# A change to a kernel

A Trainium2 kernel in raw Bass. Each change is traced through the code before it is run; then its result is given, and at the end why.

## The inputs

From the reference program:

~~~python
D_MODEL = 1024
BATCH = 1
SEQ = 1024
DEPTH = 1
N_MEM = 256
D_MIX = D_MODEL
CHUNK = 128
GM_GROUPS = 4
GM_WIDTH = D_MIX // 2
GM_DIM = GM_WIDTH // GM_GROUPS
SB_WIDTH = D_MIX - GM_WIDTH
SB_HEADS = 8
SB_HEAD_DIM = SB_WIDTH // SB_HEADS
Q_BLOCK = 128
IN_COLS = 2 * GM_WIDTH + 3 * SB_WIDTH
X_HEADS = 4
X_HEAD_DIM = D_MODEL // X_HEADS
D_FF = 4 * D_MODEL
EPS = 1e-6
kernel_name = "hybrid_gmlp_stickbreaking_memxattn_block"
_drawn_inputs = setup_inputs
def setup_inputs(seed: int = 0) -> dict:
    key = jax.random.key(seed)
    ks = jax.random.split(key, 20)
    f32 = jnp.float32
    def nrm(k, shape, scale):
        return jax.random.normal(k, shape, f32) * scale
    def gain(k, shape):
        return 1.0 + 0.02 * jax.random.normal(k, shape, f32)
    L = DEPTH
    return {
        "x": jax.random.normal(ks[0], (BATCH, SEQ, D_MODEL), f32),
        "mem": jax.random.normal(ks[1], (BATCH, N_MEM, D_MODEL), f32),
        "norm_mix_g": gain(ks[2], (L, D_MODEL)),
        "w_in": nrm(ks[3], (L, D_MODEL, IN_COLS), D_MODEL ** -0.5),
        "gm_v_norm_g": gain(ks[4], (L, GM_WIDTH)),
        "w_spatial": nrm(ks[5], (L, GM_GROUPS, CHUNK, CHUNK), 0.5 * CHUNK ** -0.5),
        "b_spatial": 1.0 + 0.01 * jax.random.normal(ks[6], (L, GM_GROUPS, CHUNK), f32),
        "head_norm_g": gain(ks[7], (L, D_MIX)),
        "w_out": nrm(ks[8], (L, D_MIX, D_MODEL), D_MIX ** -0.5),
        "norm_cross_g": gain(ks[9], (L, D_MODEL)),
        "norm_mem_g": gain(ks[10], (L, D_MODEL)),
        "w_cq": nrm(ks[11], (L, D_MODEL, D_MODEL), D_MODEL ** -0.5),
        "w_ckv": nrm(ks[12], (L, D_MODEL, 2 * D_MODEL), D_MODEL ** -0.5),
        "w_co": nrm(ks[13], (L, D_MODEL, D_MODEL), D_MODEL ** -0.5),
        "norm_ffn_g": gain(ks[14], (L, D_MODEL)),
        "w_ff1": nrm(ks[15], (L, D_MODEL, D_FF), D_MODEL ** -0.5),
        "w_ff2": nrm(ks[16], (L, D_FF, D_MODEL), D_FF ** -0.5),
        "norm_final_g": gain(ks[17], (D_MODEL,)),
    }
def setup_inputs(seed=0):
    import zlib
    import numpy as np
    out = dict(_drawn_inputs(seed))
    spreads = {}
    factors = {'norm_mix_g': 3.179,
     'gm_v_norm_g': 8.0,
     'b_spatial': 8.0,
     'head_norm_g': 3.79,
     'norm_cross_g': 8.0,
     'norm_mem_g': 8.0,
     'norm_ffn_g': 3.796,
     'norm_final_g': 2.864}
    for name, (base, spread) in spreads.items():
        noise = np.random.default_rng([zlib.crc32(name.encode()), seed]).standard_normal(out[name].shape)
        drawn = base * np.exp(spread * noise) if base else spread * noise
        out[name] = __import__('jax').numpy.asarray(drawn.astype(out[name].dtype))
    for name, factor in factors.items():
        out[name] = (out[name] * factor).astype(out[name].dtype)
    return out
~~~

## The kernel

This version passes the check below. Parts that the changes do not touch are left out, as marked.

~~~python
import concourse.bass as bass
from concourse import mybir
from concourse.alu_op_type import AluOpType as ALU
import numpy as np
F32 = mybir.dt.float32
F32R = mybir.dt.float32r
ACT = mybir.ActivationFunctionType
AX = mybir.AxisListType
P = 128
D = 1024
SEQ = 1024
TB = SEQ // P
KC = D // P
HALF = 512
GROUPS = 4
HEADS = 8
HD = 64
PAIRS = HEADS // 2
# ... lines 19 to 29 left out
N_V = 0
N_QK = N_V + 8
N_GV = N_QK + 4 * PAIRS
N_U = N_GV + 8
N_OUT = N_U + 8
N_CQ = N_OUT + 16
N_CK = N_CQ + 16
N_CV = N_CK + 16
N_CO = N_CV + 16
N_FF = N_CO + 16
# ... lines 40 to 46 stand in the diff
    def counted(m):
        if N_QK <= m < N_GV or N_CQ <= m < N_CV or m >= N_FF:
            return m % 2 == 0
        return m % 8 < 7
    return sum(counted(m) for m in range(n + 1))
# ... lines 52 to 57 stand in the diff
    base = (nc.sbuf_base + 31) // 32 * 32
    A0 = base
    B0 = A0 + 64 * KB
    H0 = B0 + 64 * KB
    WS0 = H0 + 32 * KB
    RAW0 = WS0 + 32 * KB
    MISC0 = RAW0 + 8 * KB
    misc_at = [MISC0]
    def at(name, shape, dtype, offset):
        return nc.alloc_sbuf_tensor_at(name, shape, dtype, offset=offset)
    def misc(name, shape, dtype=F32):
        t = at(name, shape, dtype, misc_at[0])
        misc_at[0] += (4 * int(np.prod(shape[1:])) + 31) // 32 * 32
        return t
    AT_ = at("actA", [P, 2, KC, SEQ], F32R, A0)
    BT_ = at("actB", [P, 2, KC, SEQ], F32R, B0)
    XSA = at("stageA", [P, KC, SEQ], F32, A0 + 32 * KB)
# ... lines 75 to 80 stand in the diff
    M_W = [896, 1024]
    BE_W = [640, 768, 896, 1024]
    MBUF = at("one_minus_beta", [P, sum(M_W)], F32, B0 + 48 * KB)
    NEGM = at("causal_neg", [P, P], F32, B0 + 48 * KB + 4 * sum(M_W))
    A_T_EVEN = misc_at[0]
    ATR = [misc("a_T_even", [P, 2, 7 * P], F32R), at("a_T_odd", [P, 2, SEQ], F32R, B0 + 56 * KB)]
# ... lines 87 to 98 stand in the diff
    MEMT = BT_[:, :, :, 0:N_MEM]
    K2T = BT_[:, :, :, N_MEM:2 * N_MEM]
    BF = at("actB_f32", [P, 2, KC, SEQ], F32, B0)
    def v2_at(part, mb, c):
        return BT_[:, part, 2 * mb + c, HALF:SEQ]
    def pt_at(v, part, mb):
        return BT_[:, part, 4 + 2 * (v % 2) + mb, HALF:SEQ]
    HID = at("hid_T", [P, 2, 4, SEQ], F32R, A0)
# ... lines 107 to 113 left out
    CG = misc("gains", [P, 5, KC])
# ... lines 115 to 118 left out
    G_MIX, G_HEAD, G_CROSS, G_MEM, G_FFN = range(5)
    PS = nc.alloc_psum_tensor("ps", [P, 8, HALF], F32)
    def f32(ap):
        return ap.bitcast(F32)
    S = {}
    def sem(name):
        S[name] = nc.alloc_semaphore(name)
        return S[name]
    raw_in = [sem(f"raw_in{i}") for i in range(RAW_SLOTS)]
    w_hi = sem("w_hi")
    w_lo_pool = sem("w_lo_pool")
    w_lo_dve = sem("w_lo_dve")
    w_used = sem("w_used")
    const_in = sem("const_in")
    const_made = sem("const_made")
    x_in = [sem(f"x_in{t}") for t in range(TB)]
    class Norm:
        def __init__(self, name):
            self.squared = sem(name + "_squared")
            self.mean = sem(name + "_mean")
            self.rstd = sem(name + "_rstd")
            self.scaled = sem(name + "_scaled")
            self.turned = sem(name + "_turned")
            self.hi = sem(name + "_hi")
            self.lo = sem(name + "_lo")
    n_x, n_h1, n_mem, n_h2, n_fin = (Norm(n) for n in ("x", "h1", "mem", "h2", "fin"))
    v_done, v_hi, v_lo = sem("v_done"), sem("v_hi"), sem("v_lo")
    proj_done, qk_hi, qk_lo, qk_now = sem("proj_done"), sem("qk_hi"), sem("qk_lo"), sem("qk_now_ready")
    z_done, z_masked, sig, scanned, a_done = sem("z_done"), sem("z_masked"), sem("sig"), sem("scanned"), sem("a_done")
# ... lines 148 to 154 stand in the diff
    a_squared, a_summed, a_mean, a_rstd, a_scaled = (sem("a_" + n) for n in ("squared", "summed", "mean", "rstd", "scaled"))
    mt_turned, mt_hi, mt_lo = sem("mt_turned"), sem("mt_hi"), sem("mt_lo")
    x2_in = [sem(f"x_again{t}") for t in range(TB)]
    wout_done, wout_added = sem("wout_done"), sem("wout_added")
    q2_done, q2_hi, q2_lo = sem("q2_done"), sem("q2_hi"), sem("q2_lo")
    mem_in = sem("mem_in")
    k2_done, k2_hi, k2_lo = sem("k2_done"), sem("k2_hi"), sem("k2_lo")
    v2_done, v2_hi, v2_lo = sem("v2_done"), sem("v2_hi"), sem("v2_lo")
    xs_done, xs_max, xs_neg, xs_exp, xs_inv, xs_prob = (sem("xs_" + n) for n in ("done", "max", "neg", "exp", "inv", "prob"))
    xt_done, xt_hi, xt_lo, xo_done, xo_hi, xo_lo = (sem(n) for n in ("xt_done", "xt_hi", "xt_lo", "xo_done", "xo_hi", "xo_lo"))
    down_done, down_added = sem("down_done"), sem("down_added")
    ff1_done, ff_relu, ff_sq, hid_hi, hid_lo = (sem(n) for n in ("ff1_done", "ff_relu", "ff_sq", "hid_hi", "hid_lo"))
    gf_in, y_made, y_out = sem("gf_in"), sem("y_made"), sem("y_out")
    def wait_lo(eng, n, more=0):
        eng.wait_ge(w_lo_dve if lo_on_vector(n) else w_lo_pool, lo_count(n) + more)
    def tok(tb, n=1):
        return slice(tb * P, (tb + n) * P)
    def xs(stage, tb):
        return stage[:, :, tok(tb)]
    def split_hi(out, src, gain=None):
        if gain is None:
            return nc.scalar.activation(out, src, ACT.Copy)
        return nc.scalar.activation(out, src, ACT.Copy, scale=gain)
    def split_lo(out, src, hi, gain=None):
        if gain is None:
            return nc.vector.tensor_tensor(out, src, f32(hi), ALU.subtract)
        return nc.vector.scalar_tensor_tensor(out, src, gain, f32(hi), ALU.mult, ALU.subtract)
    def freed(n):
        if n < N_QK:
            return (w_used, used_count(n)) if n < 7 else (v_done, TB)
        if n < N_GV:
            pair, j = divmod(n - N_QK, 4)
            return (w_used, used_count(n)) if j % 2 == 0 else (proj_done, 4 * pair + j + 1)
        for first, done in ((N_GV, gv_done), (N_U, u_done), (N_OUT, wout_done), (N_OUT + 8, wout_done), (N_CO, down_done), (N_CO + 8, down_done)):
# ... lines 189 to 200 left out
        return (w_used, used_count(n)) if kh == 0 else (ff1_done, 4 + f + 1)
    def place_free(n):
        if n < WS_SLOTS:
            return None
        if n < N_QK + 4:
            return freed(n - 8)
# ... lines 207 to 224 stand in the diff
    def unit_of(w, kh, c):
        return w.rearrange("(k p) n -> p k n", p=P)[:, 4 * kh:4 * kh + 4, bass.ds(c, P)]
    block = nc.Block()
    with block:
        @block.sync
        def _(sp):
            def load(n, src, more=0, unit=False):
# ... lines 232 to 236 left out
                sp.dma_start(dst, src).then_inc(raw_in[n % 4], 16)
# ... lines 238 to 278 left out
        def _(pool):
# ... lines 280 to 287 left out
            def row_rstd(norm, tb, width=D, src=SS, dst=RS):
# ... lines 289 to 291 left out
                pool.tensor_tensor(dst[:, tb:tb + 1], dst[:, tb:tb + 1], NEGH[:, 0:1], ALU.pow).then_inc(norm.rstd, 1)
# ... lines 293 to 299 left out
            for j in range(4):
                weight_lo(pool, N_QK + j)
            def weigh(u, s):
                tb = s % TB
                w = (tb + 1) * P
# ... lines 305 to 323 stand in the diff
            def group_rstd(which, tb, n, width, summed, mean, rstd):
                pool.wait_ge(summed, tb + 1)
                s, r = ST[:, 0, which, tb, 0:n], ST[:, 1, which, tb, 0:n]
# ... lines 327 to 335 stand in the diff
                if tb == TB - 1:
                    for n in range(N_CQ, N_CQ + 2):
                        weight_lo(pool, n)
                row_rstd(n_h1, tb)
            for n in range(N_CQ + 2, N_CQ + 8):
                weight_lo(pool, n)
# ... lines 342 to 372 left out
        def _(act):
# ... lines 374 to 380 left out
            def evac_turned(norm, tb, dst, gain, count0=0):
                for b in range(2):
                    act.wait_ge(norm.turned, 2 * tb + b + 1)
                    for k in range(4 * b, 4 * b + 4):
                        last = split_hi(dst[:, 0, k, tok(tb)], PS[:, 2 + b, tok(k % 4)], CG[:, gain, k:k + 1])
# ... lines 386 to 407 left out
            for j in range(4):
                weight_hi(act, N_QK + j)
            evac_v(TB - 1)
            def evac_proj(j, i4, dst, bank):
                act.wait_ge(proj_done, i4 + j + 1)
# ... lines 413 to 418 stand in the diff
                    n = min(4, tb + 1 - 4 * g) * P
                    count = groups_before(s) + g + 1 + g24
                    act.wait_ge(t_done, count)
                    if g == 0 and not (isinstance(u, int) and u < 2):
                        act.wait_ge(pv_done, u - 1)
                    split_hi(ATR[tb % 2][:, 0, g * HALF:g * HALF + n], PS[:, 4 + g, 0:n]).then_inc(at_hi, 1)
            def sigmoids(u, s):
                tb = s % TB
                w = (tb + 1) * P
                z0 = 2 * (s % 2)
                m0, b0 = sum(M_W[:s % 2]), sum(BE_W[:s % 4])
                zp = PS[:, z0:z0 + 2, :].rearrange("p b n -> p (b n)")[:, 0:w]
                act.wait_ge(z_masked, u + 1)
                nc.scalar.activation(BEBUF[:, b0:b0 + w], zp, ACT.Sigmoid, scale=Z_SCALE).then_inc(sig, 1)
                if not (isinstance(u, int) and u < 2):
                    act.wait_ge(a_done, u - 1)
                nc.scalar.activation(MBUF[:, m0:m0 + w], zp, ACT.Sigmoid, scale=-Z_SCALE).then_inc(sig, 1)
            act.wait_ge(v_lo, TB)
            for u in range(4):
# ... lines 438 to 508 stand in the diff
            def evac_merged(i, tb, half):
                act.wait_ge(mt_turned, i + 1)
                for k in range(4):
                    last = split_hi(AT_[:, 0, 4 * half + k, tok(tb)], PS[:, 2 + i % 2, tok(k)],
                                    CG[:, G_HEAD, 4 * half + k:4 * half + k + 1])
# ... lines 514 to 528 stand in the diff
                square_a(tb)
            gelu_u(5)
            evac_merged(4, 4, 1)
            evac_merged(5, 0, 0)
            gelu_u(6)
# ... lines 534 to 692 left out
        def _(dve):
# ... lines 694 to 716 left out
            def lo_proj(j, i4, dst, bank):
                dve.wait_ge(qk_hi, i4 + j + 1)
                half = slice((j % 2) * HALF, (j % 2 + 1) * HALF)
                split_lo(dst[:, j // 2, 1, half], PS[:, bank, :], dst[:, j // 2, 0, half]).then_inc(qk_lo, 1)
            def take_qk(i, half):
                dve.wait_ge(z_done, 16 * i)
                dve.wait_ge(qk_lo, 4 * i + 4)
                t = slice(half * HALF, (half + 1) * HALF)
                nc.vector.tensor_copy(QKC[:, :, :, t], QKN[:, :, :, t]).then_inc(qk_now, 1)
            for j in range(4):
                lo_proj(j, 0, QKC, 4 + j)
            def scan(u, s):
                w = (s % TB + 1) * P
                m0 = sum(M_W[:s % 2])
                dve.wait_ge(sig, 2 * u + 2)
                m = MBUF[:, m0:m0 + w][:, ::-1]
                nc.vector.tensor_tensor_scan(m, m, m, 1.0, ALU.mult, ALU.bypass).then_inc(scanned, 1)
            def sum_o(u, s, head):
                dve.wait_ge(pv_done, u + 1)
                nc.vector.tensor_reduce(O[:, s % TB, bass.ds(head * HD, HD)], PS[:, 6, 0:2 * HD].rearrange("p (a d) -> p d a", a=2),
                                        AX.X, ALU.add).then_inc(o_done, 1)
            def lo_a(s, g24):
                tb = s % TB
                for g in range(1 if tb < 4 else 2):
                    n = min(4, tb + 1 - 4 * g) * P
                    dve.wait_ge(at_hi, groups_before(s) + g + 1 + g24)
                    keys = slice(g * HALF, g * HALF + n)
                    split_lo(ATR[tb % 2][:, 1, keys], PS[:, 4 + g, 0:n], ATR[tb % 2][:, 0, keys]).then_inc(at_lo, 1)
            def mask(u, s):
                tb = s % TB
                b, c = 2 * (s % 2) + tb // 4, (tb % 4) * P
                dve.wait_ge(z_done, u + 1)
                nc.vector.tensor_tensor(PS[:, b, c:c + P], PS[:, b, c:c + P], NEGM[:, :], ALU.add).then_inc(z_masked, 1)
            dve.wait_ge(const_made, 5)
            for u in range(5):
                if u >= 4:
                    lo_a(u - 4, 0)
# ... lines 754 to 783 stand in the diff
            def group_scale(which, tb, n, rstd, tile, done):
                dve.wait_ge(rstd, tb + 1)
# ... lines 786 to 807 stand in the diff
                    c = 4 * half + k
                    last = split_lo(AT_[:, 1, c, tok(tb)], PS[:, 2 + i % 2, tok(k)], AT_[:, 0, c, tok(tb)], CG[:, G_HEAD, c:c + 1])
                last.then_inc(mt_lo, 1)
            def gate(half, g):
                dve.wait_ge(mix_done, 4 * half + g + 1)
                dve.wait_ge(u_gelu, 4 * half + 4)
                u = U[:, 4 * half:4 * half + 4, tok(g)]
                nc.vector.scalar_tensor_tensor(u, PS[:, 4 + g, :].rearrange("p (c d) -> p c d", c=4), BSP[:, g:g + 1], u,
                                               ALU.add, ALU.mult).then_inc(gated, 1)
            def finish_a(half):
                for tb in range(4 * half, 4 * half + 4):
                    group_sum(a_squared, 2, tb, GROUPS, a_summed)
                    if tb > 4 * half:
# ... lines 821 to 827 stand in the diff
            lo_merged(4, 4, 1)
            lo_merged(5, 0, 0)
            lo_merged(6, 5, 1)
            lo_merged(7, 1, 0)
# ... lines 832 to 974 left out
        def _(pe):
            mm = nc.tensor.matmul
            def three(out, w_hi_, w_lo_, m_hi, m_lo, first, last, between=iter(())):
                mm(out, w_hi_, m_hi, start=first, stop=False)
                next(between, None)
                mm(out, w_hi_, m_lo, start=False, stop=False)
                next(between, None)
                return mm(out, w_lo_, m_hi, start=False, stop=last)
            def turn(chunk, bank, ks):
                for q, k in enumerate(ks):
                    last = nc.tensor.transpose(PS[:, bank, tok(q)], chunk(k), ident[:, :])
                return last
# ... lines 987 to 992 left out
            def token_major(src, tb, bank, n0, done, last_block):
                for k in range(KC):
                    if tb == 0:
                        wait_lo(pe, n0 + k)
                    last = three(PS[:, bank, :], src[:, 0, k, tok(tb)], src[:, 1, k, tok(tb)], WS[:, k, 0, :], WS[:, k, 1, :],
                                 k == 0, k == KC - 1)
                    if last_block and k < KC - 1:
                        last.then_inc(w_used, 1)
                last.then_inc(done, 1)
            def feature_major(src, bank, place, n0, more, cols, done, first_half, last_half):
                for k in range(KC):
# ... lines 1004 to 1007 left out
                    last = three(PS[:, bank, 0:width], w[:, 0, :], w[:, 1, :], src[:, 0, k, cols], src[:, 1, k, cols], k == 0, k == KC - 1)
                    if last_half and k == 3:
                        last.then_inc(w_used, 1)
                last.then_inc(done, 1)
# ... lines 1012 to 1015 left out
            for tb in range(TB):
                pe.wait_ge(n_x.lo, 2 * tb + 2)
                if tb >= 2:
                    pe.wait_ge(v_lo, tb - 1)
# ... lines 1020 to 1027 stand in the diff
                    if j % 2 == 0 and k % 4 == 0:
                        wait_lo(pe, N_QK + place, 4 * pair)
                    w = WS[:, place, :, tok(k % 4)]
                    last = three(PS[:, bank, :], w[:, 0, :], w[:, 1, :], AT_[:, 0, k, halves[j % 2]], AT_[:, 1, k, halves[j % 2]],
                                 k == 0, k == KC - 1, between)
                    if j % 2 == 1 and k == 3:
                        last.then_inc(w_used, 1)
# ... lines 1035 to 1046 stand in the diff
                rows = slice(HD * hh, HD * hh + HD)
                w = (tb + 1) * P
                for b in range(1 if w <= HALF else 2):
                    keys = slice(b * HALF, min(w, (b + 1) * HALF))
                    last = three(PS[:, 2 * (s % 2) + b, 0:keys.stop - keys.start],
                                 QKC[rows, 0, 0, tok(tb)], QKC[rows, 0, 1, tok(tb)], QKC[rows, 1, 0, keys], QKC[rows, 1, 1, keys], True, True, between)
                last.then_inc(z_done, 1)
            def turn_a(u, s, g24, between=iter(())):
# ... lines 1055 to 1057 left out
                for g in range(1 if tb < 4 else 2):
                    if not (isinstance(u, int) and u == 0) and g <= (s - 1) % TB // 4:
                        pe.wait_ge(at_lo, groups_before(s - 1) + g + 1 + g24)
                    for k in range(4 * g, min(4 * g + 4, tb + 1)):
                        next(between, None)
                        last = nc.tensor.transpose(PS[:, 4 + g, tok(k % 4)], BEBUF[:, b0 + k * P:b0 + (k + 1) * P], ident[:, :])
                    last.then_inc(t_done, 1)
            def values(u, s, g24, head):
                tb = s % TB
                if s:
                    pe.wait_ge(o_done, u)
                for sb in range(tb + 1):
                    if sb % 4 == 0:
                        pe.wait_ge(at_lo, groups_before(s) + sb // 4 + 1 + g24)
                    for part in range(2):
                        last = mm(PS[:, 6, 0:2 * HD], ATR[tb % 2][:, part, tok(sb)], VHL[:, sb, head, :],
                                  start=sb == 0 and part == 0, stop=sb == tb and part == 1)
                        if sb == tb and part == 1:
                            last.then_inc(pv_done, 1)
                        yield
            pe.wait_ge(v_lo, TB)
            for u in range(4):
# ... lines 1080 to 1114 stand in the diff
                merged_at[tb, half] = i
                if half == 1:
                    pe.wait_ge(os_scaled, tb + 1)
                else:
                    pe.wait_ge(a_scaled, tb + 1)
                if i >= 2:
                    pe.wait_ge(mt_lo, i - 1)
                else:
# ... lines 1123 to 1140 stand in the diff
                if tb == 4:
                    mix(0)
            mix(1)
            turn_merged(7, 1)
            turn_merged(3, 0)
            pe.wait_ge(u_gelu, TB)
# ... lines 1147 to 1296 left out
~~~

## The check

Each version is built for the chip and then run in the instruction-level simulator with its race detector on. The run must end, and the outputs must be finite and agree with the reference within bounds. A version can fail by a data race, a semaphore race, a deadlock, NaN or inf, wrong values, a read of memory that it has not written, or a refusal by the build. The simulator fills memory that was never written with NaN and refuses most reads of bytes that still belong to an earlier tile. The race detector takes semaphore waits and drains, with what follows from them, as order. Queue order serves between TensorE's matmuls and transposes, except in the row-tile case below; on another engine it does not order a compute instruction's write after an earlier compute instruction's read, whatever the distance. It also counts as data races, when nothing orders them, two engines on one PSUM bank and 32-partition quadrant, reads included; two matmuls from different row tiles of one tiling mode into one bank and quadrant; and two Pool instructions in which different Q7 cores both read or both write the same 16 partitions, the cores being counted from each operand's start partition. A wait on an engine's compute instruction covers its earlier compute instructions. Most reads of SBUF or PSUM bytes last written under another tensor's name are refused, padding included.

## Change 1, to the kernel above

~~~diff
--- before.py
+++ after.py
@@ -40,7 +40,7 @@
 RAW_SLOTS = 4
 WS_SLOTS = 8
 def lo_on_vector(n):
-    return N_GV + 4 <= n < N_CQ or N_CO + 8 <= n < N_FF or N_CK + 8 <= n < N_CO and n % 2 == 1
+    return N_U <= n < N_CQ or N_CO + 8 <= n < N_FF or N_CK + 8 <= n < N_CO and n % 2 == 1
 def lo_count(n):
     return sum(lo_on_vector(m) == lo_on_vector(n) for m in range(n + 1))
 def used_count(n):
@@ -52,6 +52,21 @@
 def groups_before(s):
     head, tb = divmod(s, TB)
     return head * 12 + (tb if tb < 4 else 4 + 2 * (tb - 4))
+PARTS = {0: ((1, 3), (1, 4)), 1: ((1, 5), (1, 6)), 2: ((1, 7),),
+         3: ((2, 0), (2, 1)), 4: ((2, 2), (2, 3)), 5: ((2, 4), (2, 5)), 6: ((2, 6), (2, 7)),
+         7: ((3, 0), (3, 1), (3, 2)), 8: ((3, 3), (3, 4), (3, 5)), 9: ((3, 6), (3, 7)),
+         11: ((0, 0), (0, 1)), 12: ((0, 2), (0, 3)), 13: ((0, 4), (0, 5)), 14: ((0, 6), (0, 7)), 15: ((1, 0), (1, 1), (1, 2))}
+EVACUATE = {2: 1, 6: 2, 9: 3, 14: 0}
+V_STEPS = (3, 3, 3, 3, 3, 2, 2, 1)
+V_START = 12
+def v_chunks(pair, t):
+    step = 16 * (pair - (PAIRS - 2)) + t - V_START
+    for tb, n in enumerate(V_STEPS):
+        if 0 <= step < n:
+            each = -(-KC // n)
+            return [(tb, k) for k in range(each * step, min(KC, each * (step + 1)))]
+        step -= n
+    return []
 def build(nc, x, mem, norm_mix_g, w_in, gm_v_norm_g, w_spatial, b_spatial, head_norm_g, w_out,
           norm_cross_g, norm_mem_g, w_cq, w_ckv, w_co, norm_ffn_g, w_ff1, w_ff2, norm_final_g, y):
     KB = 1024
@@ -75,6 +90,7 @@
     XSB = at("stageB", [P, KC, SEQ], F32, B0 + 32 * KB)
     H = at("h", [P, TB, D], F32, H0)
     WS = at("w_split", [P, WS_SLOTS, 2, HALF], F32R, WS0)
+    WGV = at("w_split_gv", [P, 4, 2, HALF], F32R, H0)
     RAW = at("w_raw", [P, RAW_SLOTS, HALF], F32, RAW0)
     VHL = at("v_parts", [P, TB, HEADS, 2 * HD], F32R, B0)
     O = at("attn_out", [P, TB, HALF], F32, B0 + 32 * KB)
@@ -87,12 +103,13 @@
     BEBUF = at("beta", [P, sum(BE_W)], F32, WS0 + 16 * KB)
     QKN = at("qk_next", [P, 2, 2, SEQ], F32R, H0)
     QKC = at("qk_now", [P, 2, 2, SEQ], F32R, H0 + 16 * KB)
-    VN = at("v_norm", [P, 2, TB, HALF], F32R, B0)
+    VN = at("v_norm", [P, TB, 2, HALF], F32R, B0)
+    GV = at("v_gelu", [P, TB, 2, HALF], F32, B0)[:, :, 0, :]
     U = at("u_gated", [P, TB, HALF], F32, B0 + 48 * KB)
     WT = at("w_spatial_T", [P, 2, GROUPS, P], F32R, H0 + 16 * KB)
     WSP = at("w_spatial_masked", [P, GROUPS, P], F32, H0 + 20 * KB)
     GB = at("v_gain", [P, HALF], F32, H0 + 22 * KB)
-    GV = at("gelu_v", [P, 2, HALF], F32, H0 + 24 * KB)
+    SQV = at("squares_v", [P, HALF], F32, H0 + 24 * KB)
     SQ = at("squares", [P, HALF], F32, H0 + 28 * KB)
     ST = at("stats", [P, 2, 3, TB, HEADS], F32, H0 + 30 * KB)
     XM = [at("mem_tile0", [P, KC, P], F32, A0 + 7 * 4 * KB), at("mem_tile1", [P, KC, P], F32, A0 + 32 * KB + 7 * 4 * KB)]
@@ -148,7 +165,7 @@
     t_done, at_hi, at_lo, pv_done, o_done = sem("t_done"), sem("at_hi"), sem("at_lo"), sem("pv_done"), sem("o_done")
     wsp_in, wsp_masked, wt_turned, wt_hi, wt_lo = (sem(n) for n in ("wsp_in", "wsp_masked", "wt_turned", "wt_hi", "wt_lo"))
     gb_in = sem("gb_in")
-    gv_done, gv_gelu, gv_squared, gv_summed, gv_mean, gv_rstd = (sem("gv_" + n) for n in ("done", "gelu", "squared", "summed", "mean", "rstd"))
+    gv_done, gv_copied, gv_gelu, gv_squared, gv_summed, gv_mean, gv_rstd = (sem("gv_" + n) for n in ("done", "copied", "gelu", "squared", "summed", "mean", "rstd"))
     gv_gained, gv_scaled, vn_hi, vn_lo = sem("gv_gained"), sem("gv_scaled"), sem("vn_hi"), sem("vn_lo")
     os_squared, os_summed, os_mean, os_rstd, os_scaled = (sem("o_" + n) for n in ("squared", "summed", "mean", "rstd", "scaled"))
     u_done, u_gelu, mix_done, gated = sem("u_done"), sem("u_gelu"), sem("mix_done"), sem("gated")
@@ -207,18 +224,23 @@
         if n < N_GV + 4:
             return freed(n - 4)
         if n < N_GV + 8:
+            return qk_now, 2 * (PAIRS - 1)
+        if N_U + 4 <= n < N_U + 8:
             return t_done, 24 * PAIRS
         return freed(n - 8)
+    def place_of(n):
+        if N_GV + 4 <= n < N_GV + 8:
+            return WGV[:, n - N_GV - 4]
+        return WS[:, n % 4 if N_QK <= n < N_GV else n % 8]
     def weight_hi(act, n):
         act.wait_ge(raw_in[n % 4], 16 * (n // 4 + 1))
         free = place_free(n)
         if free:
             act.wait_ge(*free)
-        split_hi(WS[:, n % 8 if not N_QK <= n < N_GV else n % 4, 0, :], RAW[:, n % 4, :]).then_inc(w_hi, 1)
+        split_hi(place_of(n)[:, 0, :], RAW[:, n % 4, :]).then_inc(w_hi, 1)
     def weight_lo(eng, n):
         eng.wait_ge(w_hi, n + 1)
-        place = n % 8 if not N_QK <= n < N_GV else n % 4
-        return eng.tensor_tensor(WS[:, place, 1, :], RAW[:, n % 4, :], f32(WS[:, place, 0, :]), ALU.subtract).then_inc(
+        return eng.tensor_tensor(place_of(n)[:, 1, :], RAW[:, n % 4, :], f32(place_of(n)[:, 0, :]), ALU.subtract).then_inc(
             w_lo_dve if lo_on_vector(n) else w_lo_pool, 1)
     def cols_of(w, k, c):
         return w[k * P:(k + 1) * P, c:c + HALF]
@@ -305,19 +327,21 @@
                 m0, b0 = sum(M_W[:s % 2]), sum(BE_W[:s % 4])
                 pool.wait_ge(scanned, u + 1)
                 pool.tensor_tensor(BEBUF[:, b0:b0 + w - 1], BEBUF[:, b0:b0 + w - 1], MBUF[:, m0 + 1:m0 + w], ALU.mult).then_inc(a_done, 1)
+            for j in range(4):
+                weight_lo(pool, N_QK + 4 + j)
             for u in range(1, 4):
                 weigh(u - 1, u - 1)
-            with pool.Fori(0, PAIRS - 1) as i:
+            with pool.Fori(0, PAIRS - 2) as i:
                 for t in range(16):
                     weigh(16 * i + 3 + t, (3 + t) % 16)
-                    if t < 2:
-                        for j in (2 * t, 2 * t + 1):
-                            pool.wait_ge(w_hi, N_QK + 4 + j + 1 + 4 * i)
+                    if t in (5, 12):
+                        for j in ((0, 1) if t == 5 else (2, 3)):
+                            pool.wait_ge(w_hi, N_QK + 8 + j + 1 + 4 * i)
                             pool.tensor_tensor(WS[:, j, 1, :], RAW[:, j, :], f32(WS[:, j, 0, :]), ALU.subtract).then_inc(w_lo_pool, 1)
-            for t in range(12 + 1):
-                weigh(16 * (PAIRS - 1) + 3 + t, (3 + t) % 16)
-                if t < 4:
-                    weight_lo(pool, N_GV + t)
+            for t in range(16 + 12 + 1):
+                weigh(16 * (PAIRS - 2) + 3 + t, (3 + t) % 16)
+                for k in {5: (0, 1), 11: (2, 3), 12: (4, 5), 13: (6, 7)}.get(t, ()):
+                    weight_lo(pool, N_GV + k)
             pool.wait_ge(wsp_in, 16)
             pool.affine_select(out=WSP[:, :, :], in_=WSP[:, :, :], compare_op=ALU.is_ge, fill=0.0, base=0,
                                pattern=[[0, GROUPS], [-1, P]], channel_multiplier=1).then_inc(wsp_masked, 1)
@@ -327,9 +351,15 @@
                 pool.tensor_scalar(r, s, 1.0 / width, EPS, ALU.mult, ALU.add).then_inc(mean, 1)
                 pool.wait_ge(mean, tb + 1)
                 pool.tensor_tensor(r, r, NEGH[:, 0:n], ALU.pow).then_inc(rstd, 1)
+            pool.wait_ge(gb_in, 16)
             for tb in range(TB):
                 group_rstd(1, tb, HEADS, HD, os_summed, os_mean, os_rstd)
                 group_rstd(0, tb, GROUPS, P, gv_summed, gv_mean, gv_rstd)
+                pool.tensor_tensor(GV[:, tb, :], GV[:, tb, :], GB[:, :], ALU.mult).then_inc(gv_gained, 1)
+                pool.wait_ge(os_rstd, tb + 1)
+                o = O[:, tb, :].rearrange("p (g d) -> p g d", g=HEADS)
+                r = ST[:, 1, 1, tb, 0:HEADS].rearrange("p (g a) -> p g a", a=1).to_broadcast([P, HEADS, HD])
+                pool.tensor_tensor(o, o, r, ALU.mult).then_inc(os_scaled, 1)
             for tb in range(TB):
                 group_rstd(2, tb, GROUPS, P, a_summed, a_mean, a_rstd)
             for tb in range(TB):
@@ -413,6 +443,8 @@
                 split_hi(dst[:, j // 2, 0, (j % 2) * HALF:(j % 2 + 1) * HALF], PS[:, bank, :]).then_inc(qk_hi, 1)
             for j in range(4):
                 evac_proj(j, 0, QKC, 4 + j)
+            for j in range(4):
+                weight_hi(act, N_QK + 4 + j)
             def attn_a_hi(u, s, g24):
                 tb = s % TB
                 for g in range(1 if tb < 4 else 2):
@@ -438,71 +470,59 @@
                 if u >= 3:
                     attn_a_hi(u - 3, u - 3, 0)
                 sigmoids(u, u)
-            with act.Fori(0, PAIRS - 1) as i:
+                if u == 2:
+                    evac_proj(0, 4, QKN, 7)
+            with act.Fori(0, PAIRS - 2) as i:
                 for t in range(16):
                     s = 1 + t
                     attn_a_hi(16 * i + s, s % 16, 24 * i + 24 * (s // 16))
-                    if t < 2:
-                        for j in (2 * t, 2 * t + 1):
-                            act.wait_ge(raw_in[j], 16 * (N_QK // 4 + 2) + 16 * i)
+                    if t in (4, 11):
+                        for j in ((0, 1) if t == 4 else (2, 3)):
+                            act.wait_ge(raw_in[j], 16 * (N_QK // 4 + 3) + 16 * i)
                             if j % 2 == 0:
-                                act.wait_ge(w_used, used_count(N_QK + j) + 2 * i)
+                                act.wait_ge(w_used, used_count(N_QK + 4 + j) + 2 * i)
                             else:
-                                act.wait_ge(proj_done, 4 * i + j + 1)
+                                act.wait_ge(proj_done, 4 * i + 4 + j + 1)
                             split_hi(WS[:, j, 0, :], RAW[:, j, :]).then_inc(w_hi, 1)
-                    if t in (2, 4, 7, 10):
-                        j = (2, 4, 7, 10).index(t)
-                        evac_proj(j, 4 * i + 4, QKN, 7)
                     sigmoids(16 * i + 4 + t, (4 + t) % 16)
-            for t in range(12 + 3):
-                s = 1 + t
-                last = PAIRS - 1
-                attn_a_hi(16 * last + s, s, 24 * last)
-                if t < 4:
-                    weight_hi(act, N_GV + t)
-                if t < 12:
-                    sigmoids(16 * last + 4 + t, 4 + t)
-            act.wait_ge(z_done, 16 * PAIRS)
-            act.dma_start(WSP[:, :, :], w_spatial.rearrange("g t s -> t g s")).then_inc(wsp_in, 16)
-            act.dma_start(GB[:, :], gm_v_norm_g.rearrange("(a n) -> a n", a=1).to_broadcast([P, HALF])).then_inc(gb_in, 16)
-            for tb in range(4):
-                act.dma_start(H[:, tb, :], x[tok(tb), :]).then_inc(x2_in[tb], 16)
-            for k in range(4, KC):
-                weight_hi(act, N_GV + k)
-            def square_o(tb):
-                act.wait_ge(o_done, 16 * PAIRS)
-                if tb:
-                    act.wait_ge(gv_summed, tb)
-                nc.scalar.activation(SQ[:, :], O[:, tb, :], ACT.Square).then_inc(os_squared, 1)
-            def gelu_v(tb):
-                act.wait_ge(gv_done, tb + 1)
-                if tb >= 2:
-                    act.wait_ge(vn_lo, tb - 1)
-                nc.scalar.activation(GV[:, tb % 2, :], PS[:, tb % 2, :], ACT.Gelu_apprx_tanh).then_inc(gv_gelu, 1)
-            def square_v(tb):
-                act.wait_ge(gv_gelu, tb + 1)
-                act.wait_ge(os_summed, tb + 1)
-                nc.scalar.activation(SQ[:, :], GV[:, tb % 2, :], ACT.Square).then_inc(gv_squared, 1)
-            def hi_v(tb):
-                act.wait_ge(gv_scaled, tb + 1)
-                split_hi(VN[:, 0, tb, :], GV[:, tb % 2, :]).then_inc(vn_hi, 1)
-            for tb in range(TB):
-                if tb == 2:
-                    act.wait_ge(wt_turned, 1)
-                    split_hi(WT[:, 0, :, :], PS[:, 2, :].rearrange("p (g t) -> p g t", g=GROUPS)).then_inc(wt_hi, 1)
-                if tb < TB - 2:
-                    square_o(tb)
-                    gelu_v(tb)
-                    square_v(tb)
-                    hi_v(tb)
-            gelu_v(TB - 2)
+                    if t == 14:
+                        act.wait_ge(qk_now, 2 * i + 2)
+                    if t in EVACUATE:
+                        evac_proj(EVACUATE[t], 4 * i + (8 if t > 10 else 4), QKN, 7)
+            for pair in range(PAIRS - 2, PAIRS):
+                last = pair == PAIRS - 1
+                for t in range(15 if last else 16):
+                    s = 1 + t
+                    attn_a_hi(16 * pair + s, s % 16, 24 * pair + 24 * (s // 16))
+                    if not last:
+                        for k in {4: (0, 1), 10: (2, 3), 12: (4, 5, 6, 7)}.get(t, ()):
+                            weight_hi(act, N_GV + k)
+                    if not last or t < 12:
+                        sigmoids(16 * pair + 4 + t, (4 + t) % 16)
+                    if not last and t in EVACUATE and t < 10:
+                        evac_proj(EVACUATE[t], 4 * pair + 4, QKN, 7)
+                    if last and t == 13:
+                        act.wait_ge(z_done, 16 * PAIRS)
+                        act.dma_start(WSP[:, :, :], w_spatial.rearrange("g t s -> t g s")).then_inc(wsp_in, 16)
+                        act.dma_start(GB[:, :], gm_v_norm_g.rearrange("(a n) -> a n", a=1).to_broadcast([P, HALF])).then_inc(gb_in, 16)
             for k in range(KC):
                 weight_hi(act, N_U + k)
-            gelu_v(TB - 1)
-            for tb in range(TB - 2, TB):
-                square_o(tb)
-                square_v(tb)
-                hi_v(tb)
+            def norm_step(s):
+                if s < TB:
+                    if s == 0:
+                        act.wait_ge(o_done, 16 * PAIRS)
+                    else:
+                        act.wait_ge(os_summed, s)
+                    nc.scalar.activation(SQ[:, :], O[:, s, :], ACT.Square).then_inc(os_squared, 1)
+                    act.wait_ge(gv_copied, s + 1)
+                    nc.scalar.activation(GV[:, s, :], GV[:, s, :], ACT.Gelu_apprx_tanh).then_inc(gv_gelu, 1)
+                    act.wait_ge(gv_gelu, s + 1)
+                    if s:
+                        act.wait_ge(gv_summed, s)
+                    nc.scalar.activation(SQV[:, :], GV[:, s, :], ACT.Square).then_inc(gv_squared, 1)
+                if s:
+                    act.wait_ge(gv_scaled, s)
+                    split_hi(VN[:, s - 1, 1, :], GV[:, s - 1, :]).then_inc(vn_hi, 1)
             def gelu_u(tb):
                 act.wait_ge(u_done, tb + 1)
                 nc.scalar.activation(U[:, tb, :], PS[:, tb % 2, :], ACT.Gelu_apprx_tanh).then_inc(u_gelu, 1)
@@ -514,15 +534,20 @@
                 last.then_inc(mt_hi, 1)
             def square_a(tb):
                 act.wait_ge(gated, 4 * (tb // 4 + 1))
-                act.wait_ge(a_summed if tb else gv_summed, tb or TB)
+                act.wait_ge(a_summed if tb else os_summed, tb or TB)
                 nc.scalar.activation(SQ[:, :], U[:, tb, :], ACT.Square).then_inc(a_squared, 1)
-            gelu_u(0)
-            gelu_u(1)
-            evac_merged(0, 0, 1)
-            gelu_u(2)
-            evac_merged(1, 1, 1)
-            gelu_u(3)
-            evac_merged(2, 2, 1)
+            act.wait_ge(wt_turned, 1)
+            split_hi(WT[:, 0, :, :], PS[:, 2, :].rearrange("p (g t) -> p g t", g=GROUPS)).then_inc(wt_hi, 1)
+            for i in range(4):
+                norm_step(2 * i)
+                norm_step(2 * i + 1)
+                gelu_u(i)
+                if i == 0:
+                    for tb in range(4):
+                        act.dma_start(H[:, tb, :], x[tok(tb), :]).then_inc(x2_in[tb], 16)
+                else:
+                    evac_merged(i - 1, i - 1, 1)
+            norm_step(TB)
             gelu_u(4)
             evac_merged(3, 3, 1)
             for tb in range(4):
@@ -754,30 +779,40 @@
                 mask(u, u)
                 if u >= 1:
                     scan(u - 1, u - 1)
-            with dve.Fori(0, PAIRS - 1) as i:
+                if u == 3:
+                    lo_proj(0, 4, QKN, 7)
+            with dve.Fori(0, PAIRS - 2) as i:
                 for t in range(16):
                     sum_o(16 * i + t, t, 2 * i + t // 8)
                     lo_a((t + 1) % 16, 24 * i + 24 * ((t + 1) // 16))
-                    if t in (2, 4, 7, 10):
-                        lo_proj((2, 4, 7, 10).index(t), 4 * i + 4, QKN, 7)
                     mask(16 * i + 5 + t, (5 + t) % 16)
                     scan(16 * i + 4 + t, (4 + t) % 16)
-                    if t == 10:
-                        take_qk(i + 1, 0)
-                    if t == 11:
-                        take_qk(i + 1, 1)
-            last_pair = PAIRS - 1
-            for t in range(16):
-                u = 16 * last_pair + t
-                sum_o(u, t, 2 * last_pair + t // 8)
-                if t < 15:
-                    lo_a(1 + t, 24 * last_pair)
-                if t < 11:
-                    mask(u + 5, 5 + t)
-                if t < 12:
-                    scan(u + 4, 4 + t)
-            for k in range(4, KC):
-                weight_lo(dve, N_GV + k)
+                    if t in EVACUATE:
+                        lo_proj(EVACUATE[t], 4 * i + (8 if t > 10 else 4), QKN, 7)
+                    if t in (10, 11):
+                        take_qk(i + 1, t - 10)
+            for pair in range(PAIRS - 2, PAIRS):
+                last = pair == PAIRS - 1
+                for t in range(16):
+                    u = 16 * pair + t
+                    sum_o(u, t, 2 * pair + t // 8)
+                    if u + 1 < 16 * PAIRS:
+                        lo_a((1 + t) % 16, 24 * (pair + (1 + t) // 16))
+                    if u + 5 < 16 * PAIRS:
+                        mask(u + 5, (5 + t) % 16)
+                    if u + 4 < 16 * PAIRS:
+                        scan(u + 4, (4 + t) % 16)
+                    if not last and t in EVACUATE and t < 10:
+                        lo_proj(EVACUATE[t], 4 * pair + 4, QKN, 7)
+                    if not last and t in (10, 11):
+                        take_qk(pair + 1, t - 10)
+                    chunks = v_chunks(pair, t)
+                    if chunks and chunks[-1][1] == KC - 1:
+                        tb = chunks[-1][0]
+                        dve.wait_ge(gv_done, tb + 1)
+                        nc.vector.tensor_copy(GV[:, tb, :], PS[:, 7, :]).then_inc(gv_copied, 1)
+            for k in range(KC):
+                weight_lo(dve, N_U + k)
             def group_sum(src_sem, which, tb, n, done):
                 dve.wait_ge(src_sem, tb + 1)
                 nc.vector.tensor_reduce(ST[:, 0, which, tb, 0:n], SQ[:, :].rearrange("p (g d) -> p g d", g=n), AX.X, ALU.add).then_inc(done, 1)
@@ -786,22 +821,18 @@
                 v = tile.rearrange("p (g d) -> p g d", g=n)
                 r = ST[:, 1, which, tb, 0:n].rearrange("p (g a) -> p g a", a=1).to_broadcast([P, n, HALF // n])
                 nc.vector.tensor_tensor(v, v, r, ALU.mult).then_inc(done, 1)
-            dve.wait_ge(gb_in, 16)
-            for tb in range(TB):
-                if tb == 2:
-                    dve.wait_ge(wt_hi, 1)
-                    split_lo(WT[:, 1, :, :], PS[:, 2, :].rearrange("p (g t) -> p g t", g=GROUPS), WT[:, 0, :, :]).then_inc(wt_lo, 1)
-                if tb == TB - 2:
-                    for k in range(KC):
-                        weight_lo(dve, N_U + k)
-                group_sum(os_squared, 1, tb, HEADS, os_summed)
-                group_sum(gv_squared, 0, tb, GROUPS, gv_summed)
-                group_scale(1, tb, HEADS, os_rstd, O[:, tb, :], os_scaled)
-                nc.vector.tensor_tensor(GV[:, tb % 2, :], GV[:, tb % 2, :], GB[:, :], ALU.mult).then_inc(gv_gained, 1)
-                dve.wait_ge(gv_gained, tb + 1)
-                group_scale(0, tb, GROUPS, gv_rstd, GV[:, tb % 2, :], gv_scaled)
-                dve.wait_ge(vn_hi, tb + 1)
-                split_lo(VN[:, 1, tb, :], GV[:, tb % 2, :], VN[:, 0, tb, :]).then_inc(vn_lo, 1)
+            def norm_step(s):
+                if s < TB:
+                    group_sum(os_squared, 1, s, HEADS, os_summed)
+                    group_sum(gv_squared, 0, s, GROUPS, gv_summed)
+                if s:
+                    tb = s - 1
+                    dve.wait_ge(gv_gained, tb + 1)
+                    group_scale(0, tb, GROUPS, gv_rstd, GV[:, tb, :], gv_scaled)
+                    dve.wait_ge(vn_hi, tb + 1)
+                    split_lo(VN[:, tb, 0, :], GV[:, tb, :], VN[:, tb, 1, :]).then_inc(vn_lo, 1)
+            dve.wait_ge(wt_hi, 1)
+            split_lo(WT[:, 1, :, :], PS[:, 2, :].rearrange("p (g t) -> p g t", g=GROUPS), WT[:, 0, :, :]).then_inc(wt_lo, 1)
             def lo_merged(i, tb, half):
                 dve.wait_ge(mt_hi, i + 1)
                 for k in range(4):
@@ -821,7 +852,12 @@
                         group_scale(2, tb - 1, GROUPS, a_rstd, U[:, tb - 1, :], a_scaled)
                 group_scale(2, 4 * half + 3, GROUPS, a_rstd, U[:, 4 * half + 3, :], a_scaled)
             for i in range(4):
-                lo_merged(i, i, 1)
+                norm_step(2 * i)
+                norm_step(2 * i + 1)
+                if i:
+                    lo_merged(i - 1, i - 1, 1)
+            norm_step(TB)
+            lo_merged(3, 3, 1)
             for g in range(GROUPS):
                 gate(0, g)
             finish_a(0)
@@ -1020,8 +1056,8 @@
                 token_major(AT_, tb, tb % 2, N_V, v_done, tb == TB - 1)
                 if tb + 2 < TB:
                     turn_block(n_x, tb + 2, XSA)
-            def project(j, ks, pair, bank, between=iter(())):
-                for k in ks:
+            def project(chunks, pair, bank, between=iter(())):
+                for j, k in chunks:
                     place = 2 * (j // 2) + k // 4
                     if k == 0 and not (isinstance(pair, int) and pair == 0):
                         pe.wait_ge(qk_lo, 4 * pair + j)
@@ -1035,12 +1071,25 @@
                     if k == KC - 1:
                         last.then_inc(proj_done, 1)
             for j in range(4):
-                project(j, range(KC), 0, 4 + j)
+                project([(j, k) for k in range(KC)], 0, 4 + j)
+            def v_product(chunks, between):
+                for tb, k in chunks:
+                    if k == 0:
+                        pe.wait_ge(*((gv_copied, tb) if tb else (qk_lo, 4 * PAIRS)))
+                    if tb == 0:
+                        wait_lo(pe, N_GV + k)
+                    w = place_of(N_GV + k)
+                    last = three(PS[:, 7, :], AT_[:, 0, k, tok(tb)], AT_[:, 1, k, tok(tb)], w[:, 0, :], w[:, 1, :],
+                                 k == 0, k == KC - 1, between)
+                    if k == KC - 1:
+                        last.then_inc(gv_done, 1)
+                    elif tb == TB - 1:
+                        last.then_inc(w_used, 1)
             def logits(u, s, pair, between=iter(())):
                 hh, tb = divmod(s, TB)
                 if isinstance(u, int) and u == 0:
                     pe.wait_ge(qk_lo, 4)
-                elif s in (0, TB // 2 - 1) and not isinstance(u, int):
+                elif s in (0, TB // 2 - 1) and not (isinstance(pair, int) and pair == 0):
                     pe.wait_ge(qk_now, 2 * pair - 1 + (s > 0))
                 if not (isinstance(u, int) and u < 2):
                     pe.wait_ge(sig, 2 * u - 2)
@@ -1080,35 +1129,35 @@
                 logits(u, u, 0)
                 if u >= 3:
                     turn_a(u - 3, u - 3, 0)
-            PARTS = {1: (0, range(4)), 2: (0, range(4, 8)), 3: (1, range(4)), 4: (1, range(4, 8)),
-                     5: (2, range(3)), 6: (2, range(3, 6)), 7: (2, range(6, 8)), 8: (3, range(3)), 9: (3, range(3, 6)), 10: (3, range(6, 8))}
-            with pe.Fori(0, PAIRS - 1) as i:
+                for t in ((11,), (12,), (13, 14), (15,))[u]:
+                    project(PARTS[t], 1, 7)
+            with pe.Fori(0, PAIRS - 2) as i:
                 for t in range(16):
                     value_steps = values(16 * i + t, t, 24 * i, 2 * i + t // TB)
                     logits(16 * i + 4 + t, (4 + t) % 16, i + (4 + t) // 16)
                     turn_a(16 * i + 1 + t, (1 + t) % 16, 24 * i + 24 * (t // 15), value_steps)
-                    if t in PARTS:
-                        project(*PARTS[t], i + 1, 7, value_steps)
+                    project(PARTS.get(t, ()), i + (2 if t > 10 else 1), 7, value_steps)
                     for _ in value_steps:
                         pass
                 pe.wait_ge(o_done, 16 * i + 16)
-            for t in range(16):
-                u = 16 * (PAIRS - 1) + t
-                value_steps = values(u, t, 24 * (PAIRS - 1), 2 * (PAIRS - 1) + t // TB)
-                if t < 12:
-                    logits(u + 4, 4 + t, PAIRS - 1)
-                if t < 15:
-                    turn_a(u + 1, 1 + t, 24 * (PAIRS - 1), value_steps)
-                for _ in value_steps:
-                    pass
+            for pair in range(PAIRS - 2, PAIRS):
+                for t in range(16):
+                    u = 16 * pair + t
+                    value_steps = values(u, t, 24 * pair, 2 * pair + t // TB)
+                    if u + 4 < 16 * PAIRS:
+                        logits(u + 4, (4 + t) % 16, pair + (4 + t) // 16)
+                    if u + 1 < 16 * PAIRS:
+                        turn_a(u + 1, (1 + t) % 16, 24 * (pair + t // 15), value_steps)
+                    if pair < PAIRS - 1 and t < 10:
+                        project(PARTS[t], pair + 1, 7, value_steps)
+                    v_product(v_chunks(pair, t), value_steps)
+                    for _ in value_steps:
+                        pass
+                if pair < PAIRS - 1:
+                    pe.wait_ge(o_done, 16 * pair + 16)
             pe.wait_ge(sig, 2 * 16 * PAIRS)
-            for tb in range(TB):
-                if tb >= 2:
-                    pe.wait_ge(gv_gelu, tb - 1)
-                token_major(AT_, tb, tb % 2, N_GV, gv_done, tb == TB - 1)
-                if tb == 1:
-                    pe.wait_ge(wsp_masked, 1)
-                    turn(lambda g: WSP[:, g, :], 2, range(GROUPS)).then_inc(wt_turned, 1)
+            pe.wait_ge(wsp_masked, 1)
+            turn(lambda g: WSP[:, g, :], 2, range(GROUPS)).then_inc(wt_turned, 1)
             merged_at = {}
             def turn_merged(tb, half):
                 i = len(merged_at)
@@ -1123,18 +1172,19 @@
                     pe.wait_ge(wt_lo, 1)
                 turn(lambda k: (O if half else U)[:, tb, tok(k)], 2 + i % 2, range(4)).then_inc(mt_turned, 1)
             def mix(half):
-                pe.wait_ge(vn_lo, TB)
+                pe.wait_ge(vn_lo, 4 * half + 4)
                 for g in range(GROUPS):
                     if half == 0:
-                        pe.wait_ge((at_lo, at_lo, o_done, qk_lo)[g], (24 * PAIRS, 24 * PAIRS, 16 * PAIRS, 4 * PAIRS)[g])
+                        pe.wait_ge((at_lo, at_lo, o_done, gv_copied)[g], (24 * PAIRS, 24 * PAIRS, 16 * PAIRS, TB)[g])
                     else:
                         pe.wait_ge(gated, g + 1)
-                    v = VN[:, :, 4 * half:4 * half + 4, tok(g)]
-                    three(PS[:, 4 + g, :], WT[:, 0, g, :], WT[:, 1, g, :], v[:, 0], v[:, 1], True, True).then_inc(mix_done, 1)
+                    v = VN[:, 4 * half:4 * half + 4, :, tok(g)]
+                    three(PS[:, 4 + g, :], WT[:, 0, g, :], WT[:, 1, g, :], v[:, :, 1], v[:, :, 0], True, True).then_inc(mix_done, 1)
             AFTER_U = {1: [(0, 1)], 2: [(1, 1)], 3: [(2, 1)], 4: [(3, 1)], 5: [(4, 1), (0, 0)], 6: [(5, 1), (1, 0)],
                        7: [(6, 1), (2, 0)]}
             for tb in range(TB):
-                pe.wait_ge(u_gelu if tb >= 2 else gv_gelu, tb - 1 if tb >= 2 else TB)
+                if tb >= 2:
+                    pe.wait_ge(u_gelu, tb - 1)
                 token_major(AT_, tb, tb % 2, N_U, u_done, tb == TB - 1)
                 for at_tb, half in AFTER_U.get(tb, ()):
                     turn_merged(at_tb, half)
~~~

### Trace

1. Hunks in order.
- `lo_on_vector`: N_GV+4..7 move from `w_lo_dve` to `w_lo_pool`.
- `PARTS`, `EVACUATE`, `V_STEPS`, `v_chunks`: new schedule tables.
- Buffers: `WGV` at H0; `GV` moved to B0 as even halves of `v_gelu`; `VN` reordered; `SQV` at H0+24 KB.
- New semaphore `gv_copied`.
- `place_free`/`place_of`: N_GV+4..7 go to WGV after `qk_now` 6; N_U+4..7 wait `t_done` 96.
- Pool: earlier weight parts, loop of PAIRS-2 trips, gain and O scaling.
- ACT: prologue, loop, two unrolled pairs, `norm_step`, later x DMA.
- DVE: same loop split, copies of bank 7, `norm_step`.
- PE: `project` by chunks, `v_product`, `mix` by halves, removed `gv_gelu` waits.

2. Schedule coverage. `V_STEPS` sums to 20. Steps 0..3 are pair 2, t=12..15; steps 4..19 are pair 3, t=0..15. With n=3 the chunks are 0-2, 3-5, 6-7; with n=2, 0-3 and 4-7; with n=1, 0-7. Every (tb, k) appears once. PARTS holds j0 in t=11..14, j1 in t=15,0,1,2, j2 in t=3..6, j3 in t=7..9, each with k 0..7. The prologue does t=11..15 for pair 1, trip i does pair i+1 at t<10 and pair i+2 at t>10, and the unrolled pair 2 finishes pair 3. Complete.

3. Can bank 7 be restarted before it is emptied? `project` at k=0 waits `qk_lo, 4 * pair + j`. For pair 1 that is 4, then 5 for j1 in the prologue at u=3. ACT evacuates j0 at u=2 after `sigmoids(2)`, DVE takes the low part at u=3 after mask(3), which needs only logits(3), issued on PE before that project. In a trip, j3 ends at t=9 and j0 starts at t=11; j0 ends at t=14 and j1 starts at t=15, waiting for DVE t=14. DVE t=14 runs mask(16i+19), needing PE t=15 `logits`, which precede the project. No cycle. `v_product` starts with `qk_lo` 16, then `gv_copied, tb`.

4. QKN reuse. At t=14 ACT would overwrite QKN for pair i+2 while DVE may still copy pair i+1. `act.wait_ge(qk_now, 2 * i + 2)` covers both halves: each pair adds two. DVE's own `lo_proj` write after its earlier read is not ordered by the queue alone, but it waits `qk_hi`, which ACT raised after that wait. Closed.

5. Projection weights. Trip i loads N_QK+8+4i+j. `raw_in` target is 16*(2+3)+16i = 80+16i, equal to 16*(n//4+1) for n=16. Free conditions are `used_count(N_QK + 4 + j) + 2 * i` and `proj_done` 4i+4+j+1, both describing pair i+1. At t=4 ACT needs (1,3) and (1,7), done on PE at t=0 and 2; at t=11 it needs j3, done by t=9. Pool's `w_hi` counts N_QK+8+j+1+4i agree.

6. WGV and QKN share H0..H0+16 KB (4*2*512*4 = 16 KB). ACT writes WGV in pair 2 at t=12 after `qk_now` 6. DVE gives 6 at t=11: mask(48) needs PE logits(48) at t=12, which wait only `qk_now` 5 from DVE t=10. So that wait resolves. RAW slots: N_GV+4..7 need low parts of N_GV+0..3, which Pool makes at t=5 and 11. Pool t=11 runs weigh(46), which needs DVE t=10. Pool t=12 then follows ACT t=12. PE needs k=3..5 at t=13 and k=6,7 at t=14; Pool t=13 first needs weigh(48), thus scan(48) at DVE t=12 and sigmoids(48) at ACT t=12, with no dependence on PE t=14. No cycle. The SP load order is among the lines left out.

7. Does the GV copy destroy values still needed? VHL has 4 KB per token block, heads at 512 B each. `GV[:, tb, :]` is bytes 0..2047, heads 0..3. Pairs 2 and 3 read heads 4..7, bytes 2048..4095. Reads of heads 0..3 precede `gv_done` on PE. VN's high half lands in 2048..4095 only after ACT waited `o_done` 64. The low part goes over GV's own bytes, after `vn_hi` showed ACT's read complete. PE reads those bytes as VN, last written as VN. `v[:, :, 1]` is high and `v[:, :, 0]` low, matching the writes.

8. Norm chain. ACT gelu waits `gv_copied`; square waits `gv_gelu`; SQV reuse waits `gv_summed, s`; SQ reuse waits `os_summed, s`. Pool reaches the GV product after `gv_summed`, hence after the square's read. DVE waits both `gv_rstd` and `gv_gained` before scaling. Pool's O product waits its own `os_rstd`, and ACT's O read is behind `os_squared` then `os_summed`. All Pool operands are SBUF and start at partition 0; the Trainium skill says Pool cannot use PSUM, and none is used.
ACT step s waits `gv_scaled, s`, which DVE produces in its own step s after both sums, whose squares ACT issued earlier. No cycle.

9. Late buffers. WSP and GB overwrite QKC after `z_done` 64. SQV (24..26 KB), SQ (28..30 KB) and ST (1536 B at 30 KB) do not meet WSP, GB or WT. The x DMA into H blocks 0..3 overwrites WGV; it follows `gelu_u(0)`, which waits `u_done` 1, after all `v_product` reads. The loads of H blocks 4..7 are left out.

10. U weights. N_U+0..3 wait for w_used of N_GV+0..3, which `v_product` raises at tb=7 for k=0..6 in order, seven as `used_count` expects. N_U+4..7 sit over BEBUF (13312 B at WS0+16 KB) and wait `t_done` 96. DVE makes all eight low parts before waiting `wt_hi`, and ACT finishes the high parts before producing it.

11. PSUM at the tail. U products in banks 0,1 follow `sig` 128; tb>=2 waits `u_gelu`. Bank 2 takes the spatial transpose after `sig` 128, and merging waits `wt_lo`. `mix(0)` takes bank 7 after `gv_copied` 8, and banks 4, 5 and 6 after `at_lo` and `o_done`. `vn_lo` 4 comes in DVE step 4, before `lo_merged(1)`, so `mix(0)` at tb=4 resolves. U overwrites MBUF after ACT waited `wt_turned`, behind `wsp_masked` and so every `weigh`.

12. Weighing: no fault is found. The riskiest new access is the GV copy over VHL while attention still reads it, closed by the byte split between heads 0..3 and 4..7 with `dve.wait_ge(gv_done, tb + 1)`. The next is WGV over QKN, closed by `return qk_now, 2 * (PAIRS - 1)`. What remains uncertain is in lines left out, mainly the SP loads. The forecast is a pass.

Verdict before the run: it passes the check (chance of passing: 85 in 100).

### Result

The version failed with a data race.

~~~text
RaceCondition: Single-core race (core 0)
READ(squares_73) without proper synchronization with prior op WRITE(squares_73) which is Activation instruction #381, but this READ is only synchronized with Activation instructions through #380.
Prior Instruction I-1993 : ACT Activation wait:S[o_summed]>=1 out=[dt.float32@squares_73_set:[[512, 128], [1, 512]]] in=[dt.float32@attn_out_58_set+512:[[4096, 128], [1, 512]], 0, 1, 0] func=ActivationFunctionType.Square  update:S[o_squared]++1
Current Instruction I-4023 : DVE TensorReduce wait:S[gv_squared]>=1 out=[dt.float32@stats_74_set:[[384, 128], [1, 4]]] in=[dt.float32@squares_73_set:[[512, 128], [128, 4], [1, 128]]] op=AluOpType.add axis=AxisListType.X  update:S[gv_summed]++1
~~~

## Trying a fix

The DVE reduction I-4023 waits `gv_squared` 1 and raises `gv_summed`, so it is `group_sum(gv_squared, 0, 0, GROUPS, gv_summed)`. Yet it reads `squares`. Change 1 made ACT write GV squares to `SQV`, but `group_sum` still reads `SQ[:, :]` for every caller. ACT #380 is the step 0 square into `SQV`; #381, I-1993, squares `O[:, 1, :]` into `SQ`, waiting only `o_summed` 1, which DVE's preceding O sum raises. That square can therefore overwrite `SQ` while the second sum reads it. Even in the lucky order the sum would take O's squares for GV's variance. The repair is to give kind 0 its own buffer. Another wait before #381 would leave those sums wrong. Kinds 1 and 2 are both squared into `SQ`, so they stay.

~~~diff
--- before.py
+++ after.py
@@ -816,5 +816,6 @@
             def group_sum(src_sem, which, tb, n, done):
                 dve.wait_ge(src_sem, tb + 1)
-                nc.vector.tensor_reduce(ST[:, 0, which, tb, 0:n], SQ[:, :].rearrange("p (g d) -> p g d", g=n), AX.X, ALU.add).then_inc(done, 1)
+                squares = SQ if which else SQV
+                nc.vector.tensor_reduce(ST[:, 0, which, tb, 0:n], squares[:, :].rearrange("p (g d) -> p g d", g=n), AX.X, ALU.add).then_inc(done, 1)
             def group_scale(which, tb, n, rstd, tile, done):
                 dve.wait_ge(rstd, tb + 1)
~~~

Kind 0 now reads `SQV` after `gv_squared`, and ACT rewrites `SQV` only after `gv_summed, s`. Kind 1 reads `SQ`, guarded by `os_summed, s`; kind 2 follows through `square_a`. No count, shape or space changes: both buffers are [P, HALF]. The remaining risk is a second fault hidden behind this early stop, in the merge tail or the left-out loads into H blocks 4 to 7, one of which covers `SQV`. A pass is expected. Chance of passing: 85 in 100.

The patched version passed the check.

The run confirms that the sum over the GV squares must read `SQV`; the patched version was not run on a chip. The patch cures the fault: it gives kind 0 the operand that its wait covers. It adds no wait, keeps every part of change 1 and gives up no overlap. That H block 6 covers `SQV` follows from the printed offsets; the loads of H blocks 4 to 7 are in left-out lines, so that their order could be at fault was a guess.

## Why change 1 failed

The deciding rule is the check's: only semaphore waits, drains and what follows from them order one engine's read against another engine's write. A wait on a compute instruction's count covers the instruction that raised the count, the earlier compute instructions of its engine and what these had waited for; it does not cover a later one such as #381.

Before the change both squares used `SQ`. `square_v` waited on `os_summed`, and the next `square_o` on `gv_summed`, so each sum had read the buffer before the next write.

A chip would be harmed: the Trainium skill, in its architecture overview, says that engines run in parallel and are ordered only by semaphores. In any order the failing version's sum also takes squares of `O`, not of `GV`, so the group norm's statistics would be wrong (not run).

The trace in hindsight. Step 8 went wrong. It wrote "SQV reuse waits `gv_summed, s`; SQ reuse waits `os_summed, s`" and took each buffer as safe to rewrite. The waits are as it says, but it assumed that the `gv_squared` sum reads `SQV`, without opening `group_sum`.

That body is printed as unchanged context in the diff: `nc.vector.tensor_reduce(ST[:, 0, which, tb, 0:n], SQ[:, :]...`. No printed line of the failing version reads `SQV`. Looking for the reader of the new buffer would have shown both the wrong operand and the missing order; the patched version supplies that reader.

Step 8's sentence that Pool's GV product comes after "the square's read" through `gv_summed` does hold, since that sum waits on `gv_squared`. Step 9 checked `SQV` only for address overlap, so it missed that its contents were never consumed. Step 12's "no fault is found" rests on step 8 and falls with it. The trace named no fault at all.

To carry over. When a change splits one scratch buffer into two, find the line that reads the new one, unchanged helper bodies included, and check that each reader's wait covers the buffer it actually reads.
